# Sign convention of the SSD cumulative decay, and how the intra-chunk decay matrix is built on the Scalar and Vector engines

A Trainium2 kernel in Tile, reviewed for correctness before it was run.

## The reference

~~~python
import jax, jax.numpy as jnp
from jax import lax
import numpy as np
D_MODEL = 1024
BATCH = 1
SEQ = 1024
DEPTH = 1
DEC_BATCH = 8
DEC_SEQ = 8
PAST_LEN = 8192
PAGE_SIZE = 128
EPS = 1e-6
POOL_WINDOWS = (2, 4, 8, 16)
N_POOL_GROUPS = len(POOL_WINDOWS)
D_POOL = D_MODEL // 2
POOL_GROUP = D_POOL // N_POOL_GROUPS
POOL_BUF = max(POOL_WINDOWS) - 1
SSM_EXPAND = 2
D_INNER = SSM_EXPAND * D_MODEL
HEAD_DIM = 64
N_HEADS = D_INNER // HEAD_DIM
N_BC_GROUPS = 4
HEADS_PER_GROUP = N_HEADS // N_BC_GROUPS
D_STATE = 128
CONV_W = 4
D_XBC = D_INNER + 2 * N_BC_GROUPS * D_STATE
CHUNK = 128
N_BRANCH = 2
SPLITS = (D_POOL, 2 * D_POOL, 2 * D_POOL + D_INNER, 2 * D_POOL + D_INNER + D_XBC,
          2 * D_POOL + D_INNER + D_XBC + N_HEADS)
IN_COLS = 2 * D_POOL + D_INNER + D_XBC + N_HEADS + N_BRANCH * D_MODEL
kernel_name = "pool_ssd_gated_hybrid_step"
def rmsnorm(x, g):
    xf = x.astype(jnp.float32)
    y = xf * lax.rsqrt(jnp.mean(xf * xf, axis=-1, keepdims=True) + EPS)
    return (y * g.astype(jnp.float32)).astype(x.dtype)
def pool_mix(u, buf, pos0, pool_w, pool_scale):
    b, L, _ = u.shape
    xp = jnp.concatenate([buf.astype(u.dtype), u], axis=1)
    cs = jnp.pad(jnp.cumsum(xp.astype(jnp.float32), axis=1), ((0, 0), (1, 0), (0, 0)))
    pos = pos0 + jnp.arange(L)
    means = []
    for gi, w in enumerate(POOL_WINDOWS):
        sl = slice(gi * POOL_GROUP, (gi + 1) * POOL_GROUP)
        s = cs[:, POOL_BUF + 1:POOL_BUF + 1 + L, sl] - cs[:, POOL_BUF + 1 - w:POOL_BUF + 1 - w + L, sl]
        cnt = jnp.minimum(pos + 1, w).astype(jnp.float32)
        means.append(s / cnt[None, :, None])
    d = jnp.concatenate(means, axis=-1) - u.astype(jnp.float32)
    d = d.reshape(b, L, N_POOL_GROUPS, POOL_GROUP)
    y = jnp.einsum('blgc,gcd->blgd', d, pool_w.astype(jnp.float32)).reshape(b, L, D_POOL)
    y = y * pool_scale.astype(jnp.float32)
    return y.astype(u.dtype), xp[:, -POOL_BUF:]
def causal_conv(xbc, buf, w, bias):
    L = xbc.shape[1]
    xp = jnp.concatenate([buf.astype(xbc.dtype), xbc], axis=1)
    y = bias[None, None, :] + sum(xp[:, k:k + L] * w[k][None, None, :] for k in range(CONV_W))
    return y, xp[:, -(CONV_W - 1):]
def ssd(x, dt, A, B, C, state0):
    b, L = x.shape[:2]
    Q = CHUNK if L % CHUNK == 0 else L
    nc = L // Q
    def to_chunks(t):
        return jnp.moveaxis(t.reshape((b, nc, Q) + t.shape[2:]), 1, 0)
    xc = to_chunks(x.reshape(b, L, N_BC_GROUPS, HEADS_PER_GROUP, HEAD_DIM))
    dtc = to_chunks(dt.reshape(b, L, N_BC_GROUPS, HEADS_PER_GROUP))
    Bc, Cc = to_chunks(B), to_chunks(C)
    Ag = A.reshape(N_BC_GROUPS, HEADS_PER_GROUP)
    mask = jnp.tril(jnp.ones((Q, Q), dtype=bool))[None, :, :, None, None]
    def step(h, inp):
        xq, dq, Bq, Cq = inp
        acs = jnp.cumsum(dq * Ag, axis=1)
        seg = acs[:, :, None] - acs[:, None, :]
        decay = jnp.exp(jnp.where(mask, seg, -jnp.inf))
        cb = jnp.einsum('bign,bjgn->bijg', Cq, Bq)
        att = cb[..., None] * decay * dq[:, None]
        y = jnp.einsum('bijge,bjgep->bigep', att, xq)
        y = y + jnp.einsum('bign,bige,bgepn->bigep', Cq, jnp.exp(acs), h)
        last = acs[:, -1]
        w_in = jnp.exp(last[:, None] - acs) * dq
        h = h * jnp.exp(last)[..., None, None] + jnp.einsum('bjgn,bjge,bjgep->bgepn', Bq, w_in, xq)
        return h, y
    h0 = state0.astype(jnp.float32).reshape(b, N_BC_GROUPS, HEADS_PER_GROUP, HEAD_DIM, D_STATE)
    hT, ys = lax.scan(step, h0, (xc, dtc, Bc, Cc))
    y = jnp.moveaxis(ys, 0, 1).reshape(b, L, N_HEADS, HEAD_DIM)
    return y, hT.reshape(b, N_HEADS, HEAD_DIM, D_STATE)
def layer(x, c, pos0, pool_buf, conv_buf, ssm_state, w_ada, b_ada, norm_g, w_in, conv_w, conv_b,
          dt_bias, a_log, d_skip, ssm_norm_g, pool_w, pool_scale, w_pool_out, w_ssm_out, w_o):
    b, L, _ = x.shape
    mod = jax.nn.silu(c) @ w_ada + b_ada
    shift, scale, gate = jnp.split(mod, 3, axis=-1)
    h = rmsnorm(x, norm_g) * (1 + scale[:, None]) + shift[:, None]
    proj = h @ w_in
    u_pool, z_pool, z_ssm, xbc, dt_raw, g_raw = jnp.split(proj, SPLITS, axis=-1)
    p, pool_new = pool_mix(u_pool, pool_buf, pos0, pool_w, pool_scale)
    p = (p * jax.nn.silu(z_pool)) @ w_pool_out
    xbc_c, conv_new = causal_conv(xbc, conv_buf, conv_w, conv_b)
    xbc_c = jax.nn.silu(xbc_c).astype(jnp.float32)
    xs = xbc_c[..., :D_INNER].reshape(b, L, N_HEADS, HEAD_DIM)
    Bm = xbc_c[..., D_INNER:D_INNER + N_BC_GROUPS * D_STATE].reshape(b, L, N_BC_GROUPS, D_STATE)
    Cm = xbc_c[..., D_INNER + N_BC_GROUPS * D_STATE:].reshape(b, L, N_BC_GROUPS, D_STATE)
    dt = jax.nn.softplus(dt_raw.astype(jnp.float32) + dt_bias.astype(jnp.float32))
    A = -jnp.exp(a_log.astype(jnp.float32))
    y, ssm_new = ssd(xs, dt, A, Bm, Cm, ssm_state)
    y = (y + d_skip.astype(jnp.float32)[:, None] * xs).reshape(b, L, D_INNER)
    y = rmsnorm(y * jax.nn.silu(z_ssm.astype(jnp.float32)), ssm_norm_g)
    s = y.astype(x.dtype) @ w_ssm_out
    gates = jax.nn.sigmoid(g_raw)
    m = gates[..., :D_MODEL] * p + gates[..., D_MODEL:] * s
    x = x + gate[:, None] * (m @ w_o)
    return x, pool_new, conv_new, ssm_new
def setup_inputs(seed: int = 0) -> dict:
    key = jax.random.key(seed)
    ks = jax.random.split(key, 24)
    nrm = lambda k, shape, s: jax.random.normal(k, shape, jnp.float32) * s
    dt0 = jnp.exp(jax.random.uniform(ks[13], (DEPTH, N_HEADS), jnp.float32, np.log(1e-3), np.log(1e-1)))
    return {
        "x_prompt": nrm(ks[0], (BATCH, SEQ, D_MODEL), 1.0),
        "x_sample": nrm(ks[1], (DEC_BATCH, DEC_SEQ, D_MODEL), 1.0),
        "state_pool": nrm(ks[2], (DEPTH, DEC_BATCH, POOL_BUF, D_POOL), 1.0),
        "state_conv": nrm(ks[3], (DEPTH, DEC_BATCH, CONV_W - 1, D_XBC), 1.0),
        "state_ssm": nrm(ks[4], (DEPTH, DEC_BATCH, N_HEADS, HEAD_DIM, D_STATE), 0.5),
        "c_prompt": nrm(ks[5], (BATCH, D_MODEL), 1.0),
        "c_sample": nrm(ks[6], (DEC_BATCH, D_MODEL), 1.0),
        "w_ada": nrm(ks[7], (DEPTH, D_MODEL, 3 * D_MODEL), 0.5 * D_MODEL ** -0.5),
        "b_ada": nrm(ks[8], (DEPTH, 3 * D_MODEL), 0.02),
        "norm_g": 1.0 + nrm(ks[9], (DEPTH, D_MODEL), 0.05),
        "w_in": nrm(ks[10], (DEPTH, D_MODEL, IN_COLS), D_MODEL ** -0.5),
        "conv_w": nrm(ks[11], (DEPTH, CONV_W, D_XBC), CONV_W ** -0.5),
        "conv_b": nrm(ks[12], (DEPTH, D_XBC), 0.02),
        "dt_bias": dt0 + jnp.log(-jnp.expm1(-dt0)),
        "a_log": jnp.log(jax.random.uniform(ks[14], (DEPTH, N_HEADS), jnp.float32, 1.0, 16.0)),
        "d_skip": 1.0 + nrm(ks[15], (DEPTH, N_HEADS), 0.1),
        "ssm_norm_g": 1.0 + nrm(ks[16], (DEPTH, D_INNER), 0.05),
        "pool_w": nrm(ks[17], (DEPTH, N_POOL_GROUPS, POOL_GROUP, POOL_GROUP), POOL_GROUP ** -0.5),
        "pool_scale": 1.0 + nrm(ks[18], (DEPTH, D_POOL), 0.1),
        "w_pool_out": nrm(ks[19], (DEPTH, D_POOL, D_MODEL), D_POOL ** -0.5),
        "w_ssm_out": nrm(ks[20], (DEPTH, D_INNER, D_MODEL), D_INNER ** -0.5),
        "w_o": nrm(ks[21], (DEPTH, D_MODEL, D_MODEL), D_MODEL ** -0.5),
        "final_g": 1.0 + nrm(ks[22], (D_MODEL,), 0.05),
    }
def reference(x_prompt, x_sample, state_pool, state_conv, state_ssm, c_prompt, c_sample,
              w_ada, b_ada, norm_g, w_in, conv_w, conv_b, dt_bias, a_log, d_skip, ssm_norm_g,
              pool_w, pool_scale, w_pool_out, w_ssm_out, w_o, final_g):
    bp = x_prompt.shape[0]
    xp, xs = x_prompt, x_sample
    pp, cp, sp, ps, cs, ss = [], [], [], [], [], []
    for l in range(DEPTH):
        wl = (w_ada[l], b_ada[l], norm_g[l], w_in[l], conv_w[l], conv_b[l], dt_bias[l], a_log[l],
              d_skip[l], ssm_norm_g[l], pool_w[l], pool_scale[l], w_pool_out[l], w_ssm_out[l], w_o[l])
        xp, p_new, c_new, s_new = layer(
            xp, c_prompt, 0,
            jnp.zeros((bp, POOL_BUF, D_POOL), xp.dtype),
            jnp.zeros((bp, CONV_W - 1, D_XBC), xp.dtype),
            jnp.zeros((bp, N_HEADS, HEAD_DIM, D_STATE), jnp.float32), *wl)
        pp.append(p_new); cp.append(c_new); sp.append(s_new)
        xs, p_new, c_new, s_new = layer(xs, c_sample, PAST_LEN, state_pool[l], state_conv[l], state_ssm[l], *wl)
        ps.append(p_new); cs.append(c_new); ss.append(s_new)
    y_prompt = rmsnorm(xp, final_g)
    y_sample = rmsnorm(xs, final_g)
    return (y_prompt, y_sample, jnp.stack(pp), jnp.stack(cp), jnp.stack(sp),
            jnp.stack(ps), jnp.stack(cs), jnp.stack(ss))
_drawn_inputs = setup_inputs
def setup_inputs(seed=0):
    import zlib
    import numpy as np
    out = dict(_drawn_inputs(seed))
    spreads = {}
    factors = {'d_skip': 8.0, 'ssm_norm_g': 7.011, 'pool_scale': 5.987}
    for name, (base, spread) in spreads.items():
        noise = np.random.default_rng([zlib.crc32(name.encode()), seed]).standard_normal(out[name].shape)
        drawn = base * np.exp(spread * noise) if base else spread * noise
        out[name] = __import__('jax').numpy.asarray(drawn.astype(out[name].dtype))
    for name, factor in factors.items():
        out[name] = (out[name] * factor).astype(out[name].dtype)
    return out
~~~

## The kernel before

This version passed the check below.

Parts that the change does not touch are left out, as marked.

~~~python
from contextlib import ExitStack
import concourse.bass as bass
import concourse.tile as tile
from concourse import mybir
from concourse.masks import make_identity
from concourse._compat import with_exitstack
F32 = mybir.dt.float32
F32R = mybir.dt.float32r
AF = mybir.ActivationFunctionType
ALU = mybir.AluOpType
PSUM = bass.MemoryType.PSUM
DRAM = bass.MemoryType.DRAM
PRI = 0
PRIO = 2000
PW = (1,)
RAW = 3
FC = 3
YF = 3
DIR = 1
LAG = 1
SQ = (1, 3, 5, 7, 7, 7, 7)
WK = 7
XT = {11: (0, 1), 12: (2, 3), 13: (4, 5), 15: (6, 7)}
PLO = (1, 3, 5, 7)
TLAG = 2
TCKW = dict(schedule_with_timeline_sim=True)
P = 128
D = 1024
KT = D // P
SEQ = 1024
NB = 8
NS = 64
T = SEQ + NS
DI = 2048
NH = 32
NG = 4
DP = 512
DX = 3072
CH = 128
NC = SEQ // CH
EPS = 1e-6
C_UP, C_ZP, C_Z, C_X, C_DT, C_G = 0, 512, 1024, 3072, 6144, 6176
XG = (2, 5, 9)
BLK = tuple((a * 128, min(b * 128, 1088) - a * 128) for a, b in zip((0,) + XG, XG))
GB = ((0, 384), (384, 352), (736, 352))
WINS = (2, 4, 8, 16)
@with_exitstack
def tile_pool_ssd_step(
# ... lines 49 to 53 left out
):
# ... lines 55 to 59 left out
    cp = ctx.enter_context(tc.tile_pool(name="cp", bufs=1))
    hp = ctx.enter_context(tc.tile_pool(name="hp", bufs=16))
    gp = ctx.enter_context(tc.tile_pool(name="gp", bufs=13))
    wp = ctx.enter_context(tc.tile_pool(name="wp", bufs=3))
    sm = ctx.enter_context(tc.tile_pool(name="sm", bufs=2))
    dr = ctx.enter_context(tc.tile_pool(name="dr", bufs=1, space=DRAM))
    psA = ctx.enter_context(tc.tile_pool(name="psA", bufs=3, space=PSUM))
    psB = ctx.enter_context(tc.tile_pool(name="psB", bufs=5, space=PSUM))
    sp_cm = tc.tile_pool(name="sp", bufs=2)
    sp = sp_cm.__enter__()
    def G(shape, dt=F32):
        return gp.tile(shape, dt, tag="G", name=nm("G"))
    def H(shape, dt=F32R):
        return hp.tile(shape, dt, tag="H", name=nm("H"))
    def R(shape=(P, T), dt=F32):
        return sp.tile(list(shape), dt, tag="rp", name=nm("rp"), bufs=3)
    def PB():
        return psB.tile([P, 512], F32, tag="ps", name=nm("ps"))
    def PA():
        return psA.tile([P, 512], F32, tag="mm", name=nm("mm"))
    def const(shape, name, dt=F32):
        return cp.tile(shape, dt, tag=name, name=name)
# ... lines 82 to 85 left out
    V = nc.vector
    ident = const([P, P], "ident")
    make_identity(nc, ident)
    mask = sp.tile([P, P], F32, tag="mask", name="mask", bufs=1)
    nc.gpsimd.memset(mask, 1.0)
    nc.gpsimd.affine_select(mask, mask, [[1, P]], ALU.is_ge, 0.0, base=0, channel_multiplier=-1)
    maskS = sp.tile([NS, NB, 8], F32, tag="maskS", name="maskS", bufs=1)
# ... lines 93 to 95 left out
    blkS = sp.tile([NS, NS], F32, tag="blkS", name="blkS", bufs=1)
# ... lines 97 to 99 left out
    nc.gpsimd.affine_select(blk, blk, [[8, NB]], ALU.is_ge, 0.0, base=7, channel_multiplier=-1)
    nc.gpsimd.tensor_copy(blkS.rearrange("p (b i) -> p b i", i=8), blk.unsqueeze(2).to_broadcast([NS, NB, 8]))
    ones = const([P, P], "ones")
    nc.gpsimd.memset(ones, 1.0)
# ... lines 104 to 111 left out
    va = sp.tile([120, P], F32, tag="va", name="va", bufs=2)
    vb = sp.tile([44, P], F32, tag="va", name="vb", bufs=2)
# ... lines 114 to 130 left out
    def prep(src, nk, ncols=P, first=0):
        out = [None] * (nk // 4)
        with tc.high_priority(PRI):
          for k0 in [(k + first) % nk for k in range(0, nk, 4)]:
            raw = wp.tile([P, 4, P], F32, tag="raw", name=nm("raw"), bufs=RAW)
            load(raw[:, :, :ncols], src[k0 * P:(k0 + 4) * P, :].rearrange("(k p) c -> p k c", p=P))
            hi = wp.tile([P, 4, P], F32R, tag="whi", name=nm("whi"), bufs=4)
            lo = wp.tile([P, 4, P], F32R, tag="wlo", name=nm("wlo"), bufs=4)
            act(hi[:, :, :ncols], raw[:, :, :ncols], AF.Copy)
            nc.gpsimd.tensor_tensor(lo[:, :, :ncols], raw[:, :, :ncols], hi[:, :, :ncols].bitcast(F32), ALU.subtract)
            out[k0 // 4] = (hi, lo)
        return out
# ... lines 143 to 154 left out
    def x_norm(g3):
        for i in range((0, *XG)[g3], XG[g3]):
            xt, n = xr[i]
            sqj = G([P, D])
            with (tc.issue_after(h_ins[SQ[i - XG[0]]].ins) if g3 else ExitStack()):
                act(sqj[:n], xt[:n], AF.Square, accum_out=ss[:n, i:i + 1])
            act(rs[:n, i:i + 1], ss[:n, i:i + 1], AF.Sqrt, bias=eps[:n], scale=1.0 / D)
            V.reciprocal(rs[:n, i:i + 1], rs[:n, i:i + 1])
            V.tensor_scalar(xt[:n], xt[:n], rs[:n, i:i + 1], None, ALU.mult)
# ... lines 164 to 182 left out
    def x0_turn(k, after=None):
# ... lines 184 to 187 left out
        x0[k] = sp.tile([P, 512], F32, tag=tag, name=nm("x0"), bufs=1 if tag in ("xw", "yt") else 2)
# ... lines 189 to 209 left out
    for half in range(2):
# ... lines 211 to 216 left out
        V.tensor_tensor(md[:, m8].rearrange("p (j i) b -> p j i b", i=2),
                        ps[:, :256].rearrange("p (i j b) -> p j i b", i=2, j=4)[:, :, :, 0:9],
                        vT[:, m8].rearrange("p (j i) -> p j i", i=2).unsqueeze(3).to_broadcast([P, 4, 2, 9]), ALU.add)
        if half:
            V.tensor_tensor(md[:, m8], md[:, m8], vT[:, 16:24].unsqueeze(2).to_broadcast([P, 8, 9]), ALU.mult)
    h_ins = []
    def h_group(g3):
        o, w = BLK[g3]
        e = min(o + w, SEQ) - o
        ts = {}
        los = {}
        def low(k):
            los[k] = (nc.gpsimd if k in PLO else V).tensor_tensor(
                hl_[k][:, o:o + w], ts[k][:, :w], hh_[k][:, o:o + w].bitcast(F32), ALU.subtract)
        for k in range(KT):
            if g3 == 0:
                hh_[k] = H([P, T])
                src = x0[k]
                t = sp.tile([P, D], F32, tag="dec", name=nm("ht")) if k < DIR else src
            else:
                src = x_turn(g3, k)
                t = sp.tile([P, 512], F32, tag=("h0", "xd")[k % 2], name=nm("ht"))
# ... lines 239 to 241 left out
            if direct:
                ins = act(hi, src[:, :w], AF.Identity, scale=sc[:, 0:1], bias=sh[:, 0:1])
            with (tc.issue_after(los[k - TLAG].ins) if k - TLAG in los and g3 == 0 else ExitStack()):
                V.tensor_scalar(t[:, :e], src[:, :e], sc[:, 0:1], sh[:, 0:1], ALU.mult, ALU.add)
            if e < w:
                ts_ = t[:, e:w].rearrange("p (b i) -> p b i", i=8)
                V.tensor_tensor(ts_, src[:, e:w].rearrange("p (b i) -> p b i", i=8),
                                sc[:, 1:9].unsqueeze(2).to_broadcast([P, NB, 8]), ALU.mult)
                V.tensor_tensor(ts_, ts_, sh[:, 1:9].unsqueeze(2).to_broadcast([P, NB, 8]), ALU.add)
            if not direct:
                ins = act(hi, t[:, :w], AF.Copy)
# ... lines 253 to 277 left out
    def late_loads():
        load(va[0:96, :], conv_w[0].rearrange("k (m p) -> (k m) p", p=P))
        load(va[96:120, :], conv_b[0].rearrange("(m p) -> m p", p=P))
        V.memset(dtb, 0.0)
        load(dtb[0:NH, 0:1], dt_bias[0].rearrange("(h o) -> h o", o=1))
        dk = sm.tile([16, 2], F32, tag="stc", name="dk", bufs=2)
        load(dk, d_skip[0].rearrange("(m h) -> m h", h=2))
        dx = sm.tile([16, 2, 64], F32, tag="stc", name="dx", bufs=2)
        V.tensor_copy(dx, dk.unsqueeze(2).to_broadcast([16, 2, 64]))
        ps = PB()
        nc.tensor.transpose(ps[:, :120], va, ident[:120, :120])
        nc.tensor.transpose(ps[:, 120:136], dx.rearrange("m h r -> m (h r)"), ident[:16, :16])
        V.tensor_copy(cvT, ps[:, :120])
        V.tensor_copy(Dv, ps[:, 120:136])
    sq_acc = cp.tile([P, T], F32, tag="sqacc", name="sqacc")
    dtb = const([P, 2], "dtb")
    Dv = const([P, 16], "Dv")
    cvT = sp.tile([P, 120], F32, tag="cvT", name="cvT", bufs=1)
    acs_d = dr.tile([NH, T], F32, tag="acs_d", name="acs_d")
    E_d = dr.tile([NH, T], F32, tag="E_d", name="E_d")
    dtT = sp.tile([P, 9, NH], F32, tag="dtT", name="dtT", bufs=1)
    acT = sp.tile([P, 9, NH], F32, tag="acT", name="acT", bufs=1)
    wdT = sp.tile([P, 9, NH], F32, tag="wdT", name="wdT", bufs=1)
    wd3 = sp.tile([96, 2, NH], F32, tag="wd3", name="wd3", bufs=1)
    blk3 = sp.tile([96, 4], F32, tag="blk3", name="blk3", bufs=1)
    for rr in range(3):
        nc.gpsimd.tensor_copy(blk3[32 * rr:32 * rr + 32], blk[:32, 0:4])
    Elb = sp.tile([P, NC, NH], F32, tag="Elb", name="Elb", bufs=1)
    h_group(0)
    x_norm(1)
    x_norm(2)
    def dt_w():
        raw = [wp.tile([P, 4, P], F32, tag="raw", name=nm("raw"), bufs=RAW) for _ in range(2)]
        for i in range(2):
            load(raw[i][:, :, :NH], w_in[0, i * 512:(i + 1) * 512, C_DT:C_DT + NH].rearrange("(k p) c -> p k c", p=P))
        return raw
    def dt_unit(w):
        s = R([P, T])
        for o, n in BLK:
            ps = PA()
            for kk in range(2):
                for part in (hh_, hl_):
                    for r in range(4):
                        k = 4 * kk + r
                        mm(ps[32 * r:32 * r + 32, :n], w[kk][:, r, :NH], part[k][:, o:o + n].bitcast(F32),
                           start=(kk == 0 and part is hh_), stop=(kk == 1 and part is hl_))
            act(s[:, o:o + n], ps[:, :n], AF.Identity, bias=dtb[:, 0:1])
        F = 9 * NH
        x = sp.tile([P, 512], F32, tag="xd", name="xdt")[:, :F]
        for c0 in (0, 4, 8):
            ps = PB()
            if c0 == 8:
                V.memset(ps[NS:, :P], 0.0)
            cs = range(c0, min(c0 + 4, 9))
            for c in cs:
                n = P if c < 8 else NS
                nc.tensor.transpose(ps[:n, (c - c0) * P:(c - c0 + 1) * P], s[:, c * P:c * P + n], ident)
            V.tensor_reduce(x[:, c0 * NH:(c0 + len(cs)) * NH].rearrange("p (c h) -> p c h", h=NH),
                            ps[:, :len(cs) * P].rearrange("p (c r h) -> p c h r", r=4, h=NH),
                            axis=mybir.AxisListType.X, op=ALU.add)
        def tmp(tag, bufs):
            return sp.tile([P, 512], F32, tag=tag, name=nm(tag), bufs=bufs)[:, :F]
        r, e, q, s2, p = tmp("xd", 2), tmp("xw", 1), tmp("h0", 2), tmp("h0", 2), tmp("hT", 1)
        V.tensor_scalar(r, x, 0.0, None, ALU.max)
        act(e, x, AF.Abs)
        e_ins = act(e, e, AF.Exp, scale=-1.0)
        V.tensor_scalar(q, e, 2.0, None, ALU.add)
        V.reciprocal(q, q)
        V.tensor_tensor(e, e, q, ALU.mult)
        V.tensor_tensor(s2, e, e, ALU.mult)
        V.tensor_scalar(p, s2, 1.0 / 17, None, ALU.mult)
        for kk in (15, 13, 11, 9, 7, 5, 3):
            V.scalar_tensor_tensor(p, p, 1.0 / kk, s2, ALU.add, ALU.mult)
        V.scalar_tensor_tensor(p, p, 1.0, e, ALU.add, ALU.mult)
        dt = dtT.rearrange("p c h -> p (c h)")
        V.scalar_tensor_tensor(dt, p, 2.0, r, ALU.mult, ALU.add)
        A = sp.tile([P, NH], F32, tag="A", name="A", bufs=1)
        load(A, a_log[0].partition_broadcast(P))
        with tc.issue_after(e_ins.ins):
            act(A, A, AF.Exp)
        a = q
        V.scalar_tensor_tensor(a.rearrange("p (c h) -> p c h", h=NH), dtT, -1.0,
                               A.unsqueeze(1).to_broadcast([P, 9, NH]), ALU.mult, ALU.mult)
        pa = PB()
        mm(pa[:, :256], mask, a[:, :256], start=True, stop=True)
        mm(pa[:NS, 256:F], maskS.rearrange("p b i -> p (b i)"), a[:NS, 256:F], start=True, stop=True)
        pt = PB()
        mm(pt[:, :256], ones, a[:, :256], start=True, stop=True)
        mm(pt[:NS, 256:F], blkS, a[:NS, 256:F], start=True, stop=True)
        ac = acT.rearrange("p c h -> p (c h)")
        wd = wdT.rearrange("p c h -> p (c h)")
        for n, f in ((P, slice(0, 256)), (NS, slice(256, F))):
            V.tensor_copy(ac[:n, f], pa[:n, f])
            V.tensor_tensor(wd[:n, f], pt[:n, f], ac[:n, f], ALU.subtract)
            act(wd[:n, f], wd[:n, f], AF.Exp)
        sel3 = sp.tile([NS, 2, 3, 32], F32, tag="hst", name="sel3")
        for hf in range(2):
            nc.gpsimd.tensor_copy(sel3[:, hf], ident[:NS, 32 * hf:32 * hf + 32].unsqueeze(1).to_broadcast([NS, 3, 32]))
        wdt = tmp("yt", 1)[:NS, :NH]
        V.tensor_tensor(wdt, wdT[:NS, 8, :], dtT[:NS, 8, :], ALU.mult)
        ps = PB()
        for hf in range(2):
            mm(ps[:96, hf * NH:(hf + 1) * NH], sel3[:, hf].rearrange("p r i -> p (r i)"), wdt, start=True, stop=True)
        V.tensor_copy(wd3.rearrange("p a h -> p (a h)"), ps[:96, :2 * NH])
        act(Elb.rearrange("p c h -> p (c h)"), pt[:, :256], AF.Exp)
        at = s[:NH]
        for c0 in range(0, 9, 4):
            cs = range(c0, min(c0 + 4, 9))
            n = sum(P if c < 8 else NS for c in cs)
            ps = PB()
            for c in cs:
                m = P if c < 8 else NS
                nc.tensor.transpose(ps[:NH, (c - c0) * P:(c - c0) * P + m], acT[:m, c, :], ident[:m, :m])
            V.tensor_copy(at[:, c0 * P:c0 * P + n], ps[:NH, :n])
        store_(acs_d, at)
        E = sq_acc[:NH]
        act(E, at, AF.Exp)
        store_(E_d, E)
    pwt = sp.tile([P, 4, P], F32, tag="E2", name="pwt")
    def pool_loads():
        load(new_pool_s[0, :, 0:7, :], state_pool[0, :, 8:15, :])
    ph_, pl_, yp_ = [None] * 4, [None] * 4, [None] * 4
    def u_unit(gi, pj=None):
        def run(w):
            L = gi + 1
            up = R([P, 15 + SEQ])
            us = sp.tile([P, NB, 23], F32, tag="yt", name=nm("us"), bufs=1)
            stp = sm.tile([120, P], F32, tag="stc", name=nm("stp"), bufs=2)
            load(stp, state_pool[0, :, :, gi * P:(gi + 1) * P].rearrange("b t c -> (b t) c"))
            def done(o, n, ps):
                e = min(o + n, SEQ) - o
                act(up[:, 15 + o:15 + o + e], ps[:, :e], AF.Copy)
                if e < n:
                    act(us[:, :, 15:23], ps[:, e:n].rearrange("p (b t) -> p b t", t=8), AF.Copy)
            yield done
            V.memset(up[:, 0:15], 0.0)
            ps = PB()
            nc.tensor.transpose(ps[:, :120], stp, ident[:120, :120])
            V.tensor_copy(us[:, :, 0:15], ps[:, :120].rearrange("p (b t) -> p b t", t=15))
            u64 = sp.tile([P, NB, 8], F32, tag="hT", name=nm("u64"), bufs=1)
            nc.gpsimd.tensor_copy(u64, us[:, :, 15:23])
            ps = PB()
            nc.tensor.transpose(ps[:15, :P], up[:, SEQ:SEQ + 15], ident)
            nc.tensor.transpose(ps[:NS, P:2 * P], u64.rearrange("p b t -> p (b t)"), ident)
            o15 = sp.tile([NS, 2, P], F32, tag="xw", name=nm("o15"), bufs=1)
            act(o15[:15, 0], ps[:15, :P], AF.Copy)
            act(o15[:, 1], ps[:NS, P:2 * P], AF.Copy)
            store_(new_pool_p[0, 0, :, gi * P:(gi + 1) * P], o15[:15, 0])
            store_(new_pool_s[0, :, 7:15, gi * P:(gi + 1) * P], o15[:, 1])
            a = up
            av = us
            for l in range(L):
                st = 1 << l
                o0 = 2 * st - 1
                b = G([P, 15 + SEQ])
                bv = sp.tile([P, NB, 23], F32, tag="hst", name=nm("bv"))
                V.tensor_tensor(b[:, o0:], a[:, o0:15 + SEQ], a[:, o0 - st:15 + SEQ - st], ALU.add)
                V.tensor_tensor(bv[:, :, o0:], av[:, :, o0:], av[:, :, o0 - st:23 - st], ALU.add)
                a, av = b, bv
            wn = WINS[gi]
            d = G([P, T])
            V.scalar_tensor_tensor(d[:, :SEQ], a[:, 15:], 1.0 / wn, up[:, 15:], ALU.mult, ALU.subtract)
            e = sm.tile([P, 15], F32, tag="edge", name=nm("edge"), bufs=1)
            V.tensor_tensor(e[:, :wn - 1], a[:, 15:15 + wn - 1], rc[:, :wn - 1], ALU.mult)
            V.tensor_tensor(d[:, :wn - 1], e[:, :wn - 1], up[:, 15:15 + wn - 1], ALU.subtract)
            V.scalar_tensor_tensor(d[:, SEQ:].rearrange("p (b t) -> p b t", t=8), av[:, :, 15:], 1.0 / wn,
                                   us[:, :, 15:], ALU.mult, ALU.subtract)
            y = G([P, T])
            for o, n in BLK:
                ps = PB()
                mm(ps[:, :n], pwt[:, gi, :], d[:, o:o + n], start=True, stop=True)
                act(y[:, o:o + n], ps[:, :n], AF.Copy, scale=pscl[:, gi:gi + 1])
            yp_[gi] = y
        return run
    def zp_unit(gi):
        def run(w):
            sz = R()
            def done(o, n, ps):
                act(sz[:, o:o + n], ps[:, :n], AF.Silu)
            yield done
            y = yp_[gi]
            V.tensor_tensor(y, y, sz, ALU.mult)
            hi, lo = G([P, T], F32R), G([P, T], F32R)
            act(hi, y, AF.Copy)
            V.tensor_tensor(lo, y, hi.bitcast(F32), ALU.subtract)
            ph_[gi], pl_[gi] = hi, lo
        return run
# ... lines 465 to 488 left out
    gs_d = [dr.tile([P, T], F32, tag=f"gs{m}", name=f"gs{m}") for m in range(8)]
    m1_d = [dr.tile([P, T], F32, tag=f"m1{m}", name=f"m1{m}") for m in range(8)]
    P_d = [dr.tile([P, T], F32, tag=f"P{m}", name=f"P{m}") for m in range(8)]
    def P_unit(m):
        def run(w):
            pt = G([P, T])
            def done(o, n, ps):
                act(pt[:, o:o + n], ps[:, :n], AF.Copy)
            gemm(w, ph_, pl_, 4, done)
            store_(P_d[m], pt)
        return run
    def gpool_unit(m):
        def run(w):
            pt = R()
            load(pt, P_d[m])
            sg = G([P, T])
            def done(o, n, ps):
                act(sg[:, o:o + n], ps[:, :n], AF.Sigmoid)
                nc.gpsimd.tensor_tensor(pt[:, o:o + n], pt[:, o:o + n], sg[:, o:o + n], ALU.mult)
            proj(w, done)
            store_(m1_d[m], pt)
        return run
    def gssm_unit(m):
# ... lines 512 to 518 left out
    gate_d = dr.tile([NB + 1, D], F32, tag="gate_d", name="gate_d")
    gate_r = dr.tile([4, NB + 1, D], F32, tag="gate_r", name="gate_r")
    g4 = []
    def gate_w(i):
        half, kk = divmod(i, 2)
        out = []
        for r in range(4):
            tag = ("raw", "raw", "whi", "wlo")[r]
            raw = wp.tile([P, 512], F32, tag=tag, name=nm("gw"), bufs=RAW if r < 2 else 4)
# ... lines 528 to 555 left out
    def conv_unit(mc, store):
        def run(w):
            rp = R([P, 3 + SEQ])
            rsm = sm.tile([P, NB, 11], F32, tag="rsm", name=nm("rsm"), bufs=2)
            V.memset(rp[:, 0:3], 0.0)
            stc = sm.tile([24, P], F32, tag="stc", name=nm("stc"), bufs=2)
# ... lines 562 to 565 left out
            def done(o, n, ps):
                e = min(o + n, SEQ) - o
                act(rp[:, 3 + o:3 + o + e], ps[:, :e], AF.Copy)
                if e < n:
                    act(rsm[:, :, 3:11], ps[:, e:n].rearrange("p (b t) -> p b t", t=8), AF.Copy)
            proj(w, done)
            t27 = sm.tile([P, 27], F32, tag="t27", name=nm("t27"), bufs=2)
            nc.gpsimd.tensor_copy(t27[:, 0:3], rp[:, SEQ:SEQ + 3])
            nc.gpsimd.tensor_copy(t27[:, 3:27].rearrange("p (b t) -> p b t", t=3), rsm[:, :, 8:11])
            ps = PB()
            nc.tensor.transpose(ps[:27, :P], t27, ident)
            o27 = sm.tile([27, P], F32, tag="o27", name=nm("o27"), bufs=2)
            act(o27, ps[:27, :P], AF.Copy)
            store_(new_conv_p[0, 0, :, mc * P:(mc + 1) * P], o27[0:3])
            store_(new_conv_s[0, :, :, mc * P:(mc + 1) * P], o27[3:27])
            d = G([P, T])
            dv = d[:, SEQ:].rearrange("p (b t) -> p b t", t=8)
            V.tensor_scalar(d[:, :SEQ], rp[:, 0:SEQ], cvT[:, mc:mc + 1], cvT[:, 96 + mc:97 + mc], ALU.mult, ALU.add)
            V.tensor_scalar(dv, rsm[:, :, 0:8], cvT[:, mc:mc + 1], cvT[:, 96 + mc:97 + mc], ALU.mult, ALU.add)
            for k in range(1, 4):
                cw = cvT[:, 24 * k + mc:24 * k + mc + 1]
                V.scalar_tensor_tensor(d[:, :SEQ], rp[:, k:k + SEQ], cw, d[:, :SEQ], ALU.mult, ALU.add)
                V.scalar_tensor_tensor(dv, rsm[:, :, k:k + 8], cw, dv, ALU.mult, ALU.add)
            act(d, d, AF.Silu)
            store(d)
        return run
    xt_ = [None] * 16
    Bt_, Ct_ = [None] * NG, [None] * NG
    def put(lst, i):
        def store(d):
            lst[i] = d
        return store
    hst = [None] * NG
    def ssd_chunk(g, c):
        S = P if c < NC else NS
        o = c * P
        Bf, Cf = Bt_[g], Ct_[g]
        dec = sp.tile([P, 8, P], F32, tag="dec", name=nm("dec"))
        load(dec[:S, :, :S], acs_d[8 * g:8 * g + 8, o:o + S].partition_broadcast(S))
        if c > 0:
            E2 = sp.tile([P, 4, P], F32, tag="E2", name=nm("E2"))
            for hh in range(2):
                load(E2[64 * hh:64 * hh + 64, :, :S],
                     E_d[8 * g:8 * g + 8, o:o + S].rearrange("(q h) t -> h q t", h=2)[hh].partition_broadcast(64))
        px = PB()
        for q in range(4):
            nc.tensor.transpose(px[:S, q * P:(q + 1) * P], xt_[4 * g + q][:, o:o + S], ident)
        pxv = px[:S].rearrange("p (h d) -> p h d", d=64)
        xd = sp.tile([P, 8, 64], F32, tag="xd", name=nm("xd"))
        V.tensor_tensor(xd[:S], pxv, dtT[:S, c, 8 * g:8 * g + 8].unsqueeze(2).to_broadcast([S, 8, 64]), ALU.mult)
        if c < NC:
            xw = sp.tile([P, 8, 64], F32, tag="xw", name=nm("xw"), bufs=1)
            nc.gpsimd.tensor_tensor(xw, xd, wdT[:, c, 8 * g:8 * g + 8].unsqueeze(2).to_broadcast([P, 8, 64]), ALU.mult)
        if c < NC:
            pb = PB()
            nc.tensor.transpose(pb[:S, :P], Bf[:, o:o + S], ident)
            bth = sp.tile([P, P], F32R, tag="bt", name=nm("bth"))
            btl = sp.tile([P, P], F32R, tag="va", name=nm("btl"), bufs=2)
            act(bth, pb[:, :P], AF.Copy)
            V.tensor_tensor(btl, pb[:, :P], bth.bitcast(F32), ALU.subtract)
            xh_ = sp.tile([P, 512], F32R, tag="hT", name=nm("xwh"), bufs=1)
            xl_ = sp.tile([P, 512], F32R, tag="h0", name=nm("xwl"), bufs=2)
            xwf = xw.rearrange("p h d -> p (h d)")
            act(xh_, xwf, AF.Copy)
            nc.gpsimd.tensor_tensor(xl_, xwf, xh_.bitcast(F32), ALU.subtract)
        pc = PB()
        mm(pc[:S, :S], Bf[:, o:o + S], Cf[:, o:o + S], start=True, stop=True)
        cb = sp.tile([P, P], F32, tag="cb", name=nm("cb"))
        V.tensor_tensor(cb[:S, :S], pc[:S, :S],
                        mask[:S, :S] if c < NC else maskS.rearrange("p b i -> p (b i)"), ALU.mult)
        for h in range(8):
            V.tensor_scalar(dec[:S, h, :S], dec[:S, h, :S], acT[:S, c, 8 * g + h:8 * g + h + 1], 0.0,
                            ALU.subtract, ALU.min)
        act(dec[:S, :, :S], dec[:S, :, :S], AF.Exp)
        V.tensor_tensor(dec[:S, :, :S], dec[:S, :, :S], cb[:S, :S].unsqueeze(1).to_broadcast([S, 8, S]), ALU.mult)
        pi = PB()
        for h in range(8):
            q, hh = divmod(h, 2)
            mm(pi[64 * hh:64 * hh + 64, q * S:(q + 1) * S], xd[:S, h, :], dec[:S, h, :S], start=True, stop=True)
        if c == NC:
            t = sp.tile([P, 4, P], F32, tag="xd", name=nm("yt"))
            rep = R([P, 5, 2, 3, 32])
            for q in range(5):
                src = xt_[4 * g + q] if q < 4 else Bf
                nc.gpsimd.tensor_copy(rep[:, q], src[:, o:o + S].rearrange("p (a i) -> p a i", i=32)
                                      .unsqueeze(2).to_broadcast([P, 2, 3, 32]))
            for hf in range(2):
                px = PB()
                for q in range(4):
                    nc.tensor.transpose(px[:96, q * P:(q + 1) * P], rep[:, q, hf].rearrange("p a i -> p (a i)"), ident)
                pb = PB()
                nc.tensor.transpose(pb[:96, :P], rep[:, 4, hf].rearrange("p a i -> p (a i)"), ident)
                xs = sp.tile([P, 8, 64], F32, tag="xw", name=nm("xs"), bufs=1)
                V.tensor_tensor(xs[:96], px[:96].rearrange("p (h d) -> p h d", d=64),
                                wd3[:, hf, 8 * g:8 * g + 8].unsqueeze(2).to_broadcast([96, 8, 64]), ALU.mult)
                xh = sp.tile([P, 512], F32R, tag="yt", name=nm("xh"), bufs=1)
                xsf = xs.rearrange("p h d -> p (h d)")
                act(xh[:96], xsf[:96], AF.Copy)
                V.tensor_tensor(xh[64:96], xsf[64:96], xh[64:96].bitcast(F32), ALU.subtract)
                bx = sp.tile([P, P], F32R, tag="bt", name=nm("bx"))
                act(bx[:96], pb[:96, :P], AF.Copy)
                V.tensor_tensor(bx[32:64], pb[32:64, :P], bx[32:64].bitcast(F32), ALU.subtract)
                Bb = sp.tile([P, 4, P], F32R, tag="dec", name=nm("Bb"))
                V.tensor_tensor(Bb[:96], bx[:96].bitcast(F32).unsqueeze(1).to_broadcast([96, 4, P]),
                                blk3.unsqueeze(2).to_broadcast([96, 4, P]), ALU.mult)
                cz = sp.tile([P, 4, 32], F32, tag="cb", name=nm("cz"))
                V.memset(cz, 0.0)
                V.tensor_copy(cz[:, :, 0:8], Cf[:, o + 32 * hf:o + 32 * hf + 32].rearrange("p (b i) -> p b i", i=8))
                for q in range(4):
                    if q % 2 == 0:
                        yield
                    if q == 0:
                        po = PB()
                    h0 = sp.tile([P, 4, P], F32, tag="h0", name=nm("h0"), bufs=2)
                    sl = (slice(4 * hf, 4 * hf + 4), slice(8 * g + 2 * q, 8 * g + 2 * q + 2))
                    load(h0, state_ssm[0, sl[0], sl[1]].rearrange("b h p n -> (h p) b n"))
                    pt = PB()
                    for b in range(4):
                        nc.tensor.transpose(pt[:, b * P:(b + 1) * P], h0[:, b, :], ident)
                    hT = sp.tile([P, 512], F32, tag="hT", name=nm("hT"), bufs=1)
                    act(hT, pt, AF.Copy)
                    for b in range(4):
                        mm(po[32 * b:32 * b + 32, q * P:(q + 1) * P], cz[:, b, :], hT[:, b * P:(b + 1) * P],
                           start=True, stop=True)
                    pu = PB()
                    mm(pu, xh[:96, q * P:(q + 1) * P], Bb[:96].rearrange("p b n -> p (b n)"), start=True, stop=True)
                    for b in range(4):
                        cc = 32 * hf + 8 * b + 7
                        V.scalar_tensor_tensor(h0[:, b, :], h0[:, b, :], E2[:, q, cc:cc + 1],
                                               pu[:, b * P:(b + 1) * P], ALU.mult, ALU.add)
                    store_(new_ssm_s[0, sl[0], sl[1]].rearrange("b h p n -> (h p) b n"), h0)
                yo = sp.tile([P, 512], F32, tag="hT", name=nm("yo"), bufs=1)
                act(yo, po, AF.Copy)
                pn = PB()
                for q in range(4):
                    nc.tensor.transpose(pn[:, q * P:(q + 1) * P], yo[:, q * P:(q + 1) * P], ident)
                for q in range(4):
                    cc = slice(32 * hf, 32 * hf + 32)
                    V.tensor_tensor(t[:, q, cc].rearrange("p (b i) -> p b i", i=8),
                                    pn[:, q * P:(q + 1) * P].rearrange("p (b i) -> p b i", i=32)[:, :, 0:8],
                                    E2[:, q, cc].rearrange("p (b i) -> p b i", i=8), ALU.mult)
        elif c > 0:
            pn = PB()
            for q in range(4):
                mm(pn[:, q * S:(q + 1) * S], hst[g][:, q * P:(q + 1) * P], Cf[:, o:o + S], start=True, stop=True)
        if c > 0:
            if c < NC:
                t = sp.tile([P, 4, P], F32, tag="yt", name=nm("yt"), bufs=1)
# ... lines 714 to 721 left out
        if c < NC:
# ... lines 723 to 726 left out
            hn = sp.tile([P, 512], F32, tag="hst", name=nm("hst"))
            if c == 0:
                act(hn, pu, AF.Copy)
            else:
                nc.gpsimd.tensor_tensor(hn.rearrange("p (h d) -> p h d", d=64), hst[g].rearrange("p (h d) -> p h d", d=64),
                                Elb[:, c, 8 * g:8 * g + 8].unsqueeze(2).to_broadcast([P, 8, 64]), ALU.mult)
                V.tensor_tensor(hn, hn, pu, ALU.add)
            hst[g] = hn
            if c == NC - 1:
                pt = PB()
                for q in range(4):
                    nc.tensor.transpose(pt[:, q * P:(q + 1) * P], hn[:, q * P:(q + 1) * P], ident)
                fo = sp.tile([P, 4, P], F32, tag="h0", name=nm("fo"), bufs=2)
                act(fo, pt.rearrange("p (q n) -> p q n", n=P), AF.Copy)
                store_(new_ssm_p[0, 0, 8 * g:8 * g + 8].rearrange("(q h) p n -> (h p) q n", h=2), fo)
    SPILL = (0, 1)
    mpool = []
    def M(shape=(P, T), dt=F32):
        return mpool[0].tile(list(shape), dt, tag="m", name=nm("m"))
    y_d = {m: dr.tile([P, T], F32, tag=f"y{m}", name=f"y{m}") for g in SPILL for m in range(4 * g, 4 * g + 4)}
# ... lines 747 to 751 left out
    v_d = {m: dr.tile([P, T], F32, tag=f"v{m}", name=f"v{m}") for m in y_d}
# ... lines 753 to 805 left out
    def close_sp():
        sp_cm.__exit__(None, None, None)
        mpool.append(ctx.enter_context(tc.tile_pool(name="mp", bufs=12)))
# ... lines 809 to 832 left out
    AHEAD = 1
# ... lines 834 to 849 left out
    KO = list(range(8, 16)) + list(range(8))
# ... lines 851 to 853 left out
    def y_split(j):
        m = KO[j]
        hi, lo = H([P, T]), (M(dt=F32R) if m in (5, 6, 7) else G([P, T], F32R))
        g = vT[:, 24 + m:25 + m]
        act(hi, xt_[m], AF.Copy, scale=g)
        V.scalar_tensor_tensor(lo, xt_[m], g, hi.bitcast(F32), ALU.mult, ALU.subtract)
        yh[m], yl[m] = hi, lo
    for j in range(YF):
# ... lines 862 to 866 left out
    for o, n in BLK:
        ps = PB()
        mm(ps[:, :n], ones, sq_acc[:, o:o + n], start=True, stop=True)
        act(rstd[:, o:o + n], ps[:, :n], AF.Sqrt, bias=eps, scale=1.0 / DI)
    for o in range(0, T, P):
        V.reciprocal(rstd[:, o:min(o + P, T)], rstd[:, o:min(o + P, T)])
    ms = []
    for m in range(8):
# ... lines 875 to 901 left out
    for k in range(8):
        hi, lo = H([P, D]), (G([P, D], F32R) if k < 5 else M((P, D), F32R))
        for half in range(2):
            c = slice(half * 512, half * 512 + 512)
            raw = wp.tile([P, 512], F32, tag="raw", name=nm("raw"), bufs=RAW)
            load(raw, w_o[0, k * P:(k + 1) * P, c])
            act(hi[:, c], raw, AF.Copy)
            (nc.gpsimd if half in PW else V).tensor_tensor(lo[:, c], raw, hi[:, c].bitcast(F32), ALU.subtract)
        sh = sm.tile([P, P], F32R, tag="stc", name=nm("sh"), bufs=2)
        act(sh[:, 0:NS], ms[k][:, SEQ:], AF.Copy)
        V.tensor_tensor(sh[:, NS:P], ms[k][:, SEQ:], sh[:, 0:NS].bitcast(F32), ALU.subtract)
        def sample_mm(k=k, sh=sh, parts=(hi, lo)):
            for part in parts:
# ... lines 915 to 922 left out
        for o, n in (((0, 384), (384, 384), (768, 256)) if k == 7 else ((0, SEQ),)):
            act(hi[:, o:o + n], ms[k][:, o:o + n], AF.Copy)
            V.tensor_tensor(lo[:, o:o + n], ms[k][:, o:o + n], hi[:, o:o + n].bitcast(F32), ALU.subtract)
        mh.append(hi)
        ml.append(lo)
# ... lines 928 to 943 left out
    def sample_rows():
# ... lines 945 to 959 left out
        mm(ps[:, 0:1], selS, sso[:, 8:9], start=True, stop=True)
        act(sso[:, 8:9], ps[:, 0:1], AF.Sqrt, bias=eps, scale=1.0 / D)
        V.reciprocal(sso[:, 8:9], sso[:, 8:9])
        V.scalar_tensor_tensor(gsm, gsm, sso[:, 8:9], fgs, ALU.mult, ALU.mult)
# ... lines 964 to 966 left out
    for i in range(8):
# ... lines 968 to 994 left out
        if last_:
            act(rl, s3[:, 2:3], AF.Sqrt, bias=s3[:, 3:4], scale=1.0 / D)
            V.reciprocal(rl, rl)
            V.tensor_scalar(q[:, 0:640], q[:, 0:640], rl, None, ALU.mult)
            act(q[:, 640:D], q[:, 640:D], AF.Copy, scale=rl)
            load(out[:, 0:640], q[:, 0:640])
            store_(out[:, 640:D], q[:, 640:D])
        else:
            V.tensor_tensor(r, r, xt, ALU.add)
            act(xt, r, AF.Square, accum_out=rl)
            act(rl, rl, AF.Sqrt, bias=eps, scale=1.0 / D)
            V.reciprocal(rl, rl)
            V.scalar_tensor_tensor(r, r, rl, fg, ALU.mult, ALU.mult)
            store_(out, r)
_INS = ['x_prompt', 'x_sample', 'state_pool', 'state_conv', 'state_ssm', 'c_prompt', 'c_sample', 'w_ada', 'b_ada',
        'norm_g', 'w_in', 'conv_w', 'conv_b', 'dt_bias', 'a_log', 'd_skip', 'ssm_norm_g', 'pool_w', 'pool_scale',
        'w_pool_out', 'w_ssm_out', 'w_o', 'final_g']
_OUTS = [((1, 1024, 1024), 'float32'), ((8, 8, 1024), 'float32'), ((1, 1, 15, 512), 'float32'),
         ((1, 1, 3, 3072), 'float32'), ((1, 1, 32, 64, 128), 'float32'), ((1, 8, 15, 512), 'float32'),
         ((1, 8, 3, 3072), 'float32'), ((1, 8, 32, 64, 128), 'float32')]
def kernel(**inputs):
# ... lines 1016 to 1020 left out
    for name in _INS:
        a = _np.ascontiguousarray(inputs[name])
        arrays[f"in_{name}"] = a
        args.append(nc.dram_tensor(f"in_{name}", a.shape, mybir.dt.from_np(a.dtype), kind="ExternalInput").ap())
    for i, (shape, dtype) in enumerate(_OUTS):
        dt = mybir.dt.from_np(_np.dtype(dtype))
        args.append(nc.dram_tensor(f"out_{i}", shape, dt, kind="ExternalOutput").ap())
    with tile.TileContext(nc, **TCKW) as tc:
        tile_pool_ssd_step(tc, *args)
# ... lines 1030 to 1032 left out
~~~

## The change

The change stores the cumulative decay with positive sign, so `acT` can serve directly as the per-partition bias of an Exp activation with `scale=-1.0`. The eight Vector subtract-and-min instructions per chunk and the single large Exp become eight Exp activations, one per head. The clamp to at most one is fused with the multiply by the masked `cb`. The other users of the cumulative sum (`wdT`, `Elb`, `E_d`) restore the sign through the activation's scale.

~~~diff
--- before.py
+++ after.py
@@ -355,10 +355,10 @@
         load(A, a_log[0].partition_broadcast(P))
         with tc.issue_after(e_ins.ins):
             act(A, A, AF.Exp)
         a = q
-        V.scalar_tensor_tensor(a.rearrange("p (c h) -> p c h", h=NH), dtT, -1.0,
-                               A.unsqueeze(1).to_broadcast([P, 9, NH]), ALU.mult, ALU.mult)
+        V.tensor_tensor(a.rearrange("p (c h) -> p c h", h=NH), dtT,
+                        A.unsqueeze(1).to_broadcast([P, 9, NH]), ALU.mult)
         pa = PB()
         mm(pa[:, :256], mask, a[:, :256], start=True, stop=True)
         mm(pa[:NS, 256:F], maskS.rearrange("p b i -> p (b i)"), a[:NS, 256:F], start=True, stop=True)
         pt = PB()
@@ -368,9 +368,9 @@
         wd = wdT.rearrange("p c h -> p (c h)")
         for n, f in ((P, slice(0, 256)), (NS, slice(256, F))):
             V.tensor_copy(ac[:n, f], pa[:n, f])
             V.tensor_tensor(wd[:n, f], pt[:n, f], ac[:n, f], ALU.subtract)
-            act(wd[:n, f], wd[:n, f], AF.Exp)
+            act(wd[:n, f], wd[:n, f], AF.Exp, scale=-1.0)
         sel3 = sp.tile([NS, 2, 3, 32], F32, tag="hst", name="sel3")
         for hf in range(2):
             nc.gpsimd.tensor_copy(sel3[:, hf], ident[:NS, 32 * hf:32 * hf + 32].unsqueeze(1).to_broadcast([NS, 3, 32]))
         wdt = tmp("yt", 1)[:NS, :NH]
@@ -378,9 +378,9 @@
         ps = PB()
         for hf in range(2):
             mm(ps[:96, hf * NH:(hf + 1) * NH], sel3[:, hf].rearrange("p r i -> p (r i)"), wdt, start=True, stop=True)
         V.tensor_copy(wd3.rearrange("p a h -> p (a h)"), ps[:96, :2 * NH])
-        act(Elb.rearrange("p c h -> p (c h)"), pt[:, :256], AF.Exp)
+        act(Elb.rearrange("p c h -> p (c h)"), pt[:, :256], AF.Exp, scale=-1.0)
         at = s[:NH]
         for c0 in range(0, 9, 4):
             cs = range(c0, min(c0 + 4, 9))
             n = sum(P if c < 8 else NS for c in cs)
@@ -390,9 +390,9 @@
                 nc.tensor.transpose(ps[:NH, (c - c0) * P:(c - c0) * P + m], acT[:m, c, :], ident[:m, :m])
             V.tensor_copy(at[:, c0 * P:c0 * P + n], ps[:NH, :n])
         store_(acs_d, at)
         E = sq_acc[:NH]
-        act(E, at, AF.Exp)
+        act(E, at, AF.Exp, scale=-1.0)
         store_(E_d, E)
     pwt = sp.tile([P, 4, P], F32, tag="E2", name="pwt")
     def pool_loads():
         load(new_pool_s[0, :, 0:7, :], state_pool[0, :, 8:15, :])
@@ -633,12 +633,11 @@
         cb = sp.tile([P, P], F32, tag="cb", name=nm("cb"))
         V.tensor_tensor(cb[:S, :S], pc[:S, :S],
                         mask[:S, :S] if c < NC else maskS.rearrange("p b i -> p (b i)"), ALU.mult)
         for h in range(8):
-            V.tensor_scalar(dec[:S, h, :S], dec[:S, h, :S], acT[:S, c, 8 * g + h:8 * g + h + 1], 0.0,
-                            ALU.subtract, ALU.min)
-        act(dec[:S, :, :S], dec[:S, :, :S], AF.Exp)
-        V.tensor_tensor(dec[:S, :, :S], dec[:S, :, :S], cb[:S, :S].unsqueeze(1).to_broadcast([S, 8, S]), ALU.mult)
+            act(dec[:S, h, :S], dec[:S, h, :S], AF.Exp, bias=acT[:S, c, 8 * g + h:8 * g + h + 1], scale=-1.0)
+        V.scalar_tensor_tensor(dec[:S, :, :S], dec[:S, :, :S], 1.0,
+                               cb[:S, :S].unsqueeze(1).to_broadcast([S, 8, S]), ALU.min, ALU.mult)
         pi = PB()
         for h in range(8):
             q, hh = divmod(h, 2)
             mm(pi[64 * hh:64 * hh + 64, q * S:(q + 1) * S], xd[:S, h, :], dec[:S, h, :S], start=True, stop=True)
~~~

## The check

The check is the build for the chip, then a run in the instruction-level simulator with its race detector on. The run must end, and the outputs must be finite and agree with the reference within bounds. The ways it can end:

A. it passes
B. a data race: two accesses to the same memory (SBUF, PSUM or DRAM) that nothing orders, a PSUM bank conflict among them
C. a semaphore race: a wait that different increments can meet, or an increment or clear that is not ordered with a wait and can change what the wait sees
D. deadlock or hang: instructions wait on each other for ever, whether the build finds the cycle, the simulator stops, or the run times out
E. NaN or inf turns up in an output or on the way
F. wrong values: finite, but they differ from the reference by more than the check allows
G. a read of memory that was never written or still holds another tile's data, or an access out of bounds
H. the build refuses the kernel: no space, an operand or instruction that the hardware rules do not allow, or a check of the builder such as low-precision accumulation
I. the chip stops the program with an error

## The review, before the run

**Sign algebra.** `a` is now `dtT * exp(a_log)`, which is positive. `pa` and `pt` are therefore the negated old cumulative sum and total.
- `wd = pt - ac`, then Exp with `scale=-1.0`, gives the old `exp(last - acs)`.
- `Elb` and `E` get the same scale and keep their old values, so `E2`, `hn` and the sample state update are unchanged.
- The positive `at` goes to `acs_d`, and the shown reader is the `dec` load in `ssd_chunk`. There `exp(-acs'_i + acs'_j)` equals the old `exp(acs_i - acs_j)`.

No visible user of `acT` or `acs_d` was missed.

**Operands.** `acT[:S, c, 8 * g + h:8 * g + h + 1]` is an `[S, 1]` fp32 bias. `act` already takes pointer biases with an immediate scale (`bias=eps[:n], scale=1.0 / D`). The new `scalar_tensor_tensor` computes `min(dec, 1.0) * cb` with a broadcast second input. The removed line used the same instruction form with a broadcast. The output matches its first input exactly, so in-place use is safe.

**Ordering and slots.** `dec` keeps its tag, two buffers and first write (the load). Each activation reads and writes `dec[:S, h, :S]` after that load. The Vector multiply follows all eight and the matmuls follow it, and Tile tracks these accesses. No PSUM tile, semaphore or first-write order changes. The `issue_after(e_ins.ins)` edge is untouched.

**Uninitialised reads.** `acT` at `c == 8` is written only for 64 partitions and read with `[:S]`, S = 64. `dec` is written and read over the same `[:S, :, :S]`.

**Numerics of the kept triangle.** For i >= j the exponent is at most zero apart from rounding, and the clamp at 1 matches the old clamp at 0.

**Numerics of the discarded triangle.** This place deserves the least trust. The old code ran `ALU.subtract, ALU.min` with 0.0 before Exp, so Exp never saw a positive argument. The new code runs Exp first on the whole square, including i < j, where the argument is `acs'_j - acs'_i > 0`. The mask sits in `cb` and the clamp comes after the activation has written `dec`.

The size follows from the inputs:
- `dt_bias` is the inverse softplus of a dt0 that is log-uniform in [0.001, 0.1]. `dt_raw` has a spread near 1.1, so mean dt is about 1.7 times dt0.
- `exp(a_log)` is uniform in [1, 16].
- The corner j = 127, i = 0 sums 127 steps of dt times A. A head with dt0 = 0.08 and A = 12 reaches about 127 × 0.135 × 12 ≈ 200. The largest heads go near 300.
- fp32 exp overflows at about 88.7, which needs dt0 × A above roughly 0.4. About 15% of heads qualify, or four or five of 32. The chance that none does is well below 1%.

So Exp writes +inf into SBUF in prompt chunks. Arithmetically this is repaired: `min(inf, 1.0)` is 1, and 1 times the zero in `cb` is 0, so no inf times 0 arises. If only final outputs are examined, the result is correct and finite. If the simulator also demands finite instruction results, it stops at the first such activation, before the clamp can run. Nothing in the code bounds the exponent, so the version depends on an intermediate inf being tolerated. A min on the exponent before Exp, as in the old code, removes that dependence.

**Other numerics.** The ScalarE page describes scale and bias as one fused multiply-add, so the subtraction loses nothing against the Vector version.

Chances: A 38%, B 1%, C 0.5%, D 1%, E 55%, F 2%, G 1%, H 1%, I 0.5%.

Forecast: E.

## The result

The version produced NaN or inf.

~~~text
NonfiniteError: dt.float32@dec_486_2984_set+896:[[1024, 128], [1, 128]]_acted has 2193 nonfinite elements, 13.385009765625%
~~~

## The repair

A later version passed the same check. Against the failing version:

~~~diff
--- before.py
+++ after.py
@@ -38,18 +38,19 @@
 DX = 3072
 CH = 128
 NC = SEQ // CH
 EPS = 1e-6
 C_UP, C_ZP, C_Z, C_X, C_DT, C_G = 0, 512, 1024, 3072, 6144, 6176
 XG = (2, 5, 9)
 BLK = tuple((a * 128, min(b * 128, 1088) - a * 128) for a, b in zip((0,) + XG, XG))
 GB = ((0, 384), (384, 352), (736, 352))
 WINS = (2, 4, 8, 16)
+FAR = 1e30
 @with_exitstack
 def tile_pool_ssd_step(
     ctx: ExitStack, tc: tile.TileContext,
     x_prompt, x_sample, state_pool, state_conv, state_ssm, c_prompt, c_sample,
     w_ada, b_ada, norm_g, w_in, conv_w, conv_b, dt_bias, a_log, d_skip, ssm_norm_g,
     pool_w, pool_scale, w_pool_out, w_ssm_out, w_o, final_g,
     y_prompt, y_sample, new_pool_p, new_conv_p, new_ssm_p, new_pool_s, new_conv_s, new_ssm_s,
 ):
     nc = tc.nc
@@ -596,18 +597,24 @@
             lst[i] = d
         return store
     hst = [None] * NG
     def ssd_chunk(g, c):
         S = P if c < NC else NS
         o = c * P
         Bf, Cf = Bt_[g], Ct_[g]
         dec = sp.tile([P, 8, P], F32, tag="dec", name=nm("dec"))
         load(dec[:S, :, :S], acs_d[8 * g:8 * g + 8, o:o + S].partition_broadcast(S))
+        if c < NC:
+            nc.gpsimd.affine_select(dec, dec, [[0, 8], [1, P]], ALU.is_ge, FAR, base=0, channel_multiplier=-1)
+        else:
+            dS = dec[:S, :, :S].rearrange("p h (b i) -> p h b i", i=8)
+            nc.gpsimd.affine_select(dS, dS, [[0, 8], [8, NB], [1, 8]], ALU.is_ge, FAR, base=0, channel_multiplier=-1)
+            nc.gpsimd.affine_select(dS, dS, [[0, 8], [-8, NB], [0, 8]], ALU.is_ge, FAR, base=0, channel_multiplier=1)
         if c > 0:
             E2 = sp.tile([P, 4, P], F32, tag="E2", name=nm("E2"))
             for hh in range(2):
                 load(E2[64 * hh:64 * hh + 64, :, :S],
                      E_d[8 * g:8 * g + 8, o:o + S].rearrange("(q h) t -> h q t", h=2)[hh].partition_broadcast(64))
         px = PB()
         for q in range(4):
             nc.tensor.transpose(px[:S, q * P:(q + 1) * P], xt_[4 * g + q][:, o:o + S], ident)
         pxv = px[:S].rearrange("p (h d) -> p h d", d=64)
@@ -624,25 +631,21 @@
             act(bth, pb[:, :P], AF.Copy)
             V.tensor_tensor(btl, pb[:, :P], bth.bitcast(F32), ALU.subtract)
             xh_ = sp.tile([P, 512], F32R, tag="hT", name=nm("xwh"), bufs=1)
             xl_ = sp.tile([P, 512], F32R, tag="h0", name=nm("xwl"), bufs=2)
             xwf = xw.rearrange("p h d -> p (h d)")
             act(xh_, xwf, AF.Copy)
             nc.gpsimd.tensor_tensor(xl_, xwf, xh_.bitcast(F32), ALU.subtract)
         pc = PB()
         mm(pc[:S, :S], Bf[:, o:o + S], Cf[:, o:o + S], start=True, stop=True)
-        cb = sp.tile([P, P], F32, tag="cb", name=nm("cb"))
-        V.tensor_tensor(cb[:S, :S], pc[:S, :S],
-                        mask[:S, :S] if c < NC else maskS.rearrange("p b i -> p (b i)"), ALU.mult)
         for h in range(8):
             act(dec[:S, h, :S], dec[:S, h, :S], AF.Exp, bias=acT[:S, c, 8 * g + h:8 * g + h + 1], scale=-1.0)
-        V.scalar_tensor_tensor(dec[:S, :, :S], dec[:S, :, :S], 1.0,
-                               cb[:S, :S].unsqueeze(1).to_broadcast([S, 8, S]), ALU.min, ALU.mult)
+        V.tensor_tensor(dec[:S, :, :S], dec[:S, :, :S], pc[:S, :S].unsqueeze(1).to_broadcast([S, 8, S]), ALU.mult)
         pi = PB()
         for h in range(8):
             q, hh = divmod(h, 2)
             mm(pi[64 * hh:64 * hh + 64, q * S:(q + 1) * S], xd[:S, h, :], dec[:S, h, :S], start=True, stop=True)
         if c == NC:
             t = sp.tile([P, 4, P], F32, tag="xd", name=nm("yt"))
             rep = R([P, 5, 2, 3, 32])
             for q in range(5):
                 src = xt_[4 * g + q] if q < 4 else Bf
~~~

## Which parts matter

Each of these was run through the same check:

- only the part of the repair at lines 47 to 47 (from `@with_exitstack`) of the failing version: produced NaN or inf, as before
- only the part of the repair at lines 633 to 639 (from `cb = sp.tile([P, P], F32, tag="cb", name=nm("cb"))`) of the failing version: produced NaN or inf, as before
- the repair without its part at lines 605 to 605 (from `if c > 0:`) of the failing version: produced NaN or inf, as before
- the repair without its part at lines 633 to 639 (from `cb = sp.tile([P, P], F32, tag="cb", name=nm("cb"))`) of the failing version: passed the check

## Why

The fault is the order of Exp and clamp in `ssd_chunk`. The old code ran `ALU.subtract, ALU.min` against 0.0 before Exp, so no positive argument reached Exp. The failing version runs `act(dec[:S, h, :S], dec[:S, h, :S], AF.Exp, bias=acT[:S, c, 8 * g + h:8 * g + h + 1], scale=-1.0)` on the whole square. It clamps only afterwards, with `ALU.min` in the `scalar_tensor_tensor`.

Partition j of `dec` is loaded with the row acs'_i and its bias is acs'_j, where acs' is the cumulative sum that is now positive. The activation computes exp(acs'_j - acs'_i). `mask` keeps i >= j, where the argument is at most about zero. For i < j the argument is a sum of j - i positive steps dt·A, and fp32 exp overflows above about 88.7.

The message fits this instruction. Offset 896 is 7 × 128, so the slice is `dec[:S, 7, :S]`. The row step 1024 is 8 × 128, and 128 by 128 means S = 128, so this is a prompt chunk. The count 2193 of 16384 is the printed 13.385%.

The discarded triangle has 128·127/2 = 8128 elements, so about 27% of it overflowed. If steps were even, lags from 62 up would hold 66·67/2 = 2211 elements. That is close to 2193 and implies about 88.7/62 = 1.43 per step, which is a rate the inputs can give.

The cure is the `affine_select` block placed after the load of `dec`, together with its constant `FAR = 1e30`. For i < j it replaces acs'_i with 1e30 before Exp, so the argument is about -1e30 and the result is 0. In the sample chunk two selects do the same: one keeps 8b + i >= p, the other p >= 8b, which together leave only the causal part of each sequence's own block. This removes the overflow itself; it does not hide it from the check.

The runs of parts decide this:
- The repair without the `cb` part passed, so the selects with `FAR` suffice even beside the old mask and clamp.
- The repair without the selects still produced NaN or inf.
- `FAR` alone changes nothing, as no instruction uses it.
- The edit at `cb` alone also fails. It only touches what happens around and after Exp.

The edit at `cb` is therefore clean-up. Once Exp yields zeros in the discarded part, the mask in `cb` and the clamp at 1 are redundant, and `dec` can be multiplied by `pc` directly.

The sign changes in `a`, `wd`, `Elb` and `E` have no part in the fault: the repair leaves them as they were and passes.

Some points stay open. The message says "nonfinite", not inf; that it is +inf follows from the arithmetic. It does not name g or c. The sample chunk probably never overflowed, since its sums span only eight steps, but no run separates it. Whether the failing version's final outputs would have been right was not run. On paper min(inf, 1) is 1, and 1 times the masked zero is 0. Restoring a clamp on the exponent before Exp should also cure it: the version before the change had one and passed, but that edit was not run on the failing version.

## On a chip

Probably only the checker objects: by the code the clamp turns an infinite factor into 1 and the zero in `cb` removes it, and nothing shown says that a chip stops on a nonfinite intermediate. Exactly what ScalarE's Exp returns on a chip for a large finite argument, and how VectorE's min treats inf, is not stated on a page, and the runs shown were in the simulator, so clean results on a chip are not proved.

## The review in hindsight

The review named the cause and the letter. The deciding step was to ask what the full square feeds to Exp, and not only the kept triangle: "The new code runs Exp first on the whole square, including i < j". It then put numbers on it from `dt_bias` and `a_log`, with a corner value near 200 against a limit of 88.7. The count of 2193 implies, with even steps, about 1.43 per step, or roughly 180 at the corner of that head, so the estimate is of the right size.

It also said that a simulator demanding finite instruction results would stop "at the first such activation, before the clamp can run". The message agrees: the slice is one head's 128 by 128 block, the shape that the activation writes, while the later multiply covers all eight heads.

The 38% kept for a pass came from not knowing whether an intermediate inf is tolerated, and the review said so. Nothing in the kernel's code could settle that, but the list of endings pointed to a stop: E counts NaN or inf "in an output or on the way". Apart from that there is no real flaw in the reasoning.

## What to carry to other kernels

When a clamp or mask is moved from before an Exp to after it, work out the largest argument over the whole region that the instruction covers, including the elements that are later discarded. Multiplying by a zero mask or taking a min afterwards does not undo a nonfinite write: this check stopped on the intermediate. Mask the argument before the Exp with a large finite value of the right sign, as the passing version does with `FAR`.
